# A change to a kernel

A Trainium2 kernel in Tile. Each change is traced through the code before it is run; then its result is given, and at the end why.

## The inputs

From the reference program:

~~~python
D_MODEL = 1024
BATCH = 1
SEQ = 2048
DEPTH = 2
GRID_W = 64
CTX_LEN = 256
EPS = 1e-6
ROPE_THETA = 10000.0
Q_BLOCK = 128
A_HEADS = 8
A_NOPE = 64
A_ROPE = 32
A_V = 64
A_QK = A_NOPE + A_ROPE
KV_LORA = 256
Q_LORA = 768
A_WIDTH = A_HEADS * A_V
B_HEADS = 4
B_DK = 64
B_DV = 128
B_KW = B_HEADS * B_DK
B_WIDTH = B_HEADS * B_DV
GATE_RANK = 16
GATE_TAU = 16.0
CHUNK = 64
C_HEADS = 16
C_HD = 64
C_WIDTH = C_HEADS * C_HD
WIN_ROWS = 8
WIN_COLS = 16
EVEN_SPLITS = (Q_LORA, KV_LORA, A_ROPE, A_WIDTH, B_KW, B_KW, B_WIDTH, 2 * GATE_RANK, B_WIDTH)
EVEN_IN = sum(EVEN_SPLITS)
ODD_IN = 4 * C_WIDTH
N_EVEN = (DEPTH + 1) // 2
N_ODD = DEPTH // 2
kernel_name = "hybrid_mla_gla_natten_prefix_dit"
_drawn_inputs = setup_inputs
def setup_inputs(seed: int = 0) -> dict:
    key = jax.random.key(seed)
    ks = jax.random.split(key, 23)
    D = D_MODEL
    def normal(i, shape, s=1.0):
        return s * jax.random.normal(ks[i], shape, jnp.float32)
    def gain(i, shape):
        return 1.0 + normal(i, shape, 0.05)
    return {
        "x": normal(0, (BATCH, SEQ, D)),
        "c": normal(1, (BATCH, D)),
        "ctx": normal(2, (BATCH, CTX_LEN, D)),
        "c_ctx": normal(3, (D,)),
        "norm_g": gain(4, (DEPTH, D)),
        "ada_w": normal(5, (DEPTH, D, 3 * D), 0.5 * D ** -0.5),
        "ada_b": normal(6, (DEPTH, 3 * D), 0.02),
        "ev_w_in": normal(7, (N_EVEN, D, EVEN_IN), D ** -0.5),
        "ev_q_norm": gain(8, (N_EVEN, Q_LORA)),
        "ev_w_uq": normal(9, (N_EVEN, Q_LORA, A_HEADS * A_QK), Q_LORA ** -0.5),
        "ev_kv_norm": gain(10, (N_EVEN, KV_LORA)),
        "ev_w_ukv": normal(11, (N_EVEN, KV_LORA, A_HEADS * (A_NOPE + A_V)), KV_LORA ** -0.5),
        "ev_q_gain": gain(12, (N_EVEN, A_QK)),
        "ev_k_gain": gain(13, (N_EVEN, A_QK)),
        "ev_gate_w": normal(14, (N_EVEN, 2, GATE_RANK, B_KW), GATE_RANK ** -0.5),
        "ev_gate_b": normal(15, (N_EVEN, 2, B_KW), 0.1),
        "ev_gla_norm": gain(16, (N_EVEN, B_WIDTH)),
        "ev_w_out": normal(17, (N_EVEN, A_WIDTH + B_WIDTH, D), (A_WIDTH + B_WIDTH) ** -0.5),
        "od_w_in": normal(18, (N_ODD, D, ODD_IN), D ** -0.5),
        "od_q_gain": gain(19, (N_ODD, C_HD)),
        "od_k_gain": gain(20, (N_ODD, C_HD)),
        "od_rpb": normal(21, (N_ODD, C_HEADS, 2 * WIN_ROWS - 1, 2 * WIN_COLS - 1), 0.1),
        "od_w_out": normal(22, (N_ODD, C_WIDTH, D), C_WIDTH ** -0.5),
    }
def setup_inputs(seed=0):
    import zlib
    import numpy as np
    out = dict(_drawn_inputs(seed))
    spreads = {}
    factors = {'ctx': 3.381,
     'norm_g': 4.144,
     'ada_b': 3.806,
     'ev_q_norm': 8.0,
     'ev_w_uq': 6.519,
     'ev_kv_norm': 8.0,
     'ev_q_gain': 8.0,
     'ev_k_gain': 8.0,
     'ev_gate_b': 8.0,
     'ev_gla_norm': 7.983,
     'od_q_gain': 8.0,
     'od_k_gain': 8.0,
     'od_rpb': 8.0}
    for name, (base, spread) in spreads.items():
        noise = np.random.default_rng([zlib.crc32(name.encode()), seed]).standard_normal(out[name].shape)
        drawn = base * np.exp(spread * noise) if base else spread * noise
        out[name] = jnp.asarray(drawn.astype(out[name].dtype))
    for name, factor in factors.items():
        out[name] = (out[name] * factor).astype(out[name].dtype)
    return out
~~~

## The kernel

This version passes the check below. Parts that the changes do not touch are left out, as marked.

~~~python
import numpy as np
from contextlib import ExitStack
import concourse.bacc as _bacc
import concourse.bass as bass
import concourse.tile as tile
from concourse import mybir
from concourse.bass_utils import run_bass_kernel_spmd
from concourse.masks import make_identity
F32 = mybir.dt.float32
F32R = mybir.dt.float32r
AF = mybir.ActivationFunctionType
ALU = mybir.AluOpType
AX = mybir.AxisListType
PSUM = bass.MemoryType.PSUM
P = 128
D = 1024
KD = D // P
SEQ = 2048
CTX = 256
T = SEQ + CTX
NT = T // P
NCT = CTX // P
# ... lines 23 to 37 left out
    n, w, _ = AXES[ax]
# ... lines 39 to 55 left out
def pieces(kind, ax, g, a, n):
    blocks, u = BLOCKS[kind][ax], AXES[ax][2]
    out = []
    for p in range(n):
# ... lines 60 to 62 left out
        else:
            out.append([p, i, 1])
    return out
Q_TABLE = [(g, c, *rect("q", g, c)[0], *rect("q", g, c)[1]) for g in (0, 1, 3) for c in (0, 1, 3)]
class Kern:
    HALF = slice(0, 512), slice(512, D)
    def __init__(self, tc, nc, ins, scr):
# ... lines 70 to 75 stand in the diff
        return es.enter_context(self.tc.tile_pool(name=name, bufs=bufs, space=space, **kw))
    def tl(self, pool, shape, tag, dt=F32, bufs=None):
        self.n += 1
        kw = {} if bufs is None else {"bufs": bufs}
        return pool.tile(shape, dt, tag=tag, name=f"{tag}_{self.n}", **kw)
    def act(self, out, in_, func=AF.Copy, **kw):
        return self.nc.scalar.activation(out, in_, func, **kw)
    def load(self, out, in_):
        with self.tc.issue_after(self.chain.ins) if self.chain else ExitStack():
            self.chain = self.nc.sync.dma_start(out, in_)
        return self.chain
    def mm3(self, out, lhs, rhs, ks, start=True, stop=True):
        lh, ll = lhs
# ... lines 89 to 94 left out
    def mm3_steps(self, out, lhs, rhs, ks, start=True, stop=True):
        lh, ll = lhs
        rh, rl = rhs
        n = len(ks)
        for j, k in enumerate(ks):
            self.nc.tensor.matmul(out, lh(k), rh(k), start=start and j == 0, stop=False)
            self.nc.tensor.matmul(out, lh(k), rl(k), start=False, stop=False)
            yield self.nc.tensor.matmul(out, ll(k), rh(k), start=False, stop=stop and j == n - 1)
    def weave(self, main, side, ratio, lag, head=0):
        due, done, over = -float(head * ratio), [], 0.0
        while True:
            with ExitStack() as es:
                n = len(done) - lag - 1 + int(over)
                if n >= 0:
                    es.enter_context(self.tc.issue_after(done[min(n, len(done) - 1)].ins))
                if next(main, self) is self:
                    break
            self.pump()
            due += ratio
            while due >= 1:
                due -= 1
                r = next(side, None)
                if r is None:
                    over += 1
                else:
                    done.append(r)
        for _ in side:
            pass
    def held(self, steps):
        while True:
            with self.tc.issue_after(self.evicted.ins):
                if next(steps, self) is self:
                    return
            yield
# ... lines 129 to 134 left out
    def turn(self, n):
        while n and self.later:
            if next(self.later[0], self) is self:
                self.later.pop(0)
            else:
                n -= 1
    def drain(self):
        while self.ahead:
            for _ in self.ahead.pop(0):
                pass
    @staticmethod
    def cells(tiles, js, keep=lambda t, j: True, head=2, tail=2):
        n = len(tiles)
        groups = [tiles[:head]] + [[t] for t in tiles[head : n - tail]] + [tiles[n - tail :]]
        return [(t, j) for g in groups for j in js for t in g if keep(t, j)]
    def stream(self, cells, hT, cell, prep, done=None):
        last = {}
        for n, (t, j) in enumerate(cells):
            last["t", t] = last["j", j] = n
        tiles = list(dict.fromkeys(t for t, _ in cells))
        for t in tiles[: self.hbufs]:
            if t not in hT:
                hT[t] = prep(t)
        for n, (t, j) in enumerate(cells):
            yield from cell(t, j)
            if last["j", j] == n and done:
                done(j)
            if last["t", t] == n:
                i = tiles.index(t) + self.hbufs
                if i < len(tiles) and tiles[i] not in hT:
                    del hT[t]
                    hT[tiles[i]] = prep(tiles[i])
# ... lines 167 to 171 left out
    def consts(self, es):
# ... lines 173 to 175 left out
        self.ident = self.tl(cp, [P, P], "ident")
# ... lines 177 to 189 left out
        self.act(th[:], cond[:], AF.Tanh, scale=0.5)
        nc.vector.scalar_tensor_tensor(out=th[:], in0=th[:], scalar=1.0, in1=cond[:], op0=ALU.add, op1=ALU.mult)
        nc.vector.tensor_scalar(out=self.condT[:], in0=th[:], scalar1=0.5, scalar2=None, op0=ALU.mult)
        self.pick = self.tl(cp, [P, 2, 2], "pick")
        nc.gpsimd.memset(self.pick[:], 0.0)
        for c in range(2):
            nc.gpsimd.memset(self.pick[:, c, c : c + 1], 1.0)
# ... lines 197 to 202 stand in the diff
        nc.sync.dma_start(bias[:], self.i["ada_bc"])
        wide = self.tl(sp, [P, KD, 64], "cond64", bufs=1)
        nc.gpsimd.memset(wide[:], 0.0)
        nc.vector.tensor_copy(wide[:, :, :2], self.condT[:])
        sel = self.tl(sp, [P, 2], "adasel", bufs=1)
        nc.vector.tensor_tensor(out=sel[:], in0=self.ident[:, :2], in1=self.ident[:, 64:66], op=ALU.add)
        for n, b in enumerate((0, 2, 1, 3)):
            ps = self.tl(pp, [P, 512], tags[0], bufs=2)
            for hf in range(2):
                w = self.tl(sp, [P, 4, 512], "adaw", bufs=8)
                nc.sync.dma_start(w[:], self.i["ada_w"][0, :, b, hf * 4 : hf * 4 + 4, :])
                for k in range(4):
                    r = slice((k % 2) * 64, (k % 2) * 64 + 64)
                    nc.tensor.matmul(ps[r, :], wide[:, hf * 4 + k, :], w[:, k, :], start=hf == 0 and k < 2, stop=hf == 1 and k > 1)
            row = self.tl(sp, [P, 512], "adarow", bufs=2)
            self.act(row[:], ps[:])
            pt = self.tl(pp, [P, 512], tags[1], bufs=2)
# ... lines 220 to 249 left out
    def ada_row(self, l, b, ps, sp, pp, tag):
# ... lines 251 to 253 left out
        row = br
        nc.vector.tensor_tensor(out=row[:], in0=ps[:2, :], in1=br[:], op=ALU.add)
        if b < 4:
            pt = self.tl(pp, [P, 512], tag, bufs=2)
# ... lines 258 to 270 left out
    def prep_pool(self, es, name, side, bufs, wbufs):
        self.prp = self.pool(es, name, bufs=2, side=side, reuse_waits="tile")
        self.hbufs, self.wbufs = bufs, wbufs
    def prep(self, l, t, src, pp, tag, last=None, xp=None):
        parts = None if l else self.parts()
        return self.modulate(l, t, *self.transposed(t, src, pp, tag, xp, parts), last)
    def parts(self):
        return [self.tl(self.prp, [P, KD, P], "h" + z, F32R, bufs=self.hbufs) for z in ("hi", "lo")]
    def transposed(self, t, src, pp, tag, xp, parts):
        nc, sp = self.nc, self.prp
# ... lines 281 to 284 left out
        ps = [self.tl(pp, [P, 4, P], tag[0], bufs=tag[1]) for _ in range(2)]
        if parts:
            self.act(parts[1][:].rearrange("p k t -> p (k t)"), x[:], AF.Square, accum_out=ss[:, 0:1])
            self.rpow(ss[:, 1:2], ss[:, 0:1], 1.0 / D, EPS)
            nc.vector.tensor_scalar(out=x[:], in0=x[:], scalar1=ss[:, 1:2], scalar2=None, op0=ALU.mult)
        else:
            for g in range(2):
                self.act(ps[g][:].rearrange("p k t -> p (k t)"), x[:, self.HALF[g]], AF.Square, accum_out=ss[:, g : g + 1])
            nc.gpsimd.tensor_scalar(out=ss[:, 1:2], in0=ss[:, 0:1], scalar1=ss[:, 1:2], scalar2=EPS * D, op0=ALU.add, op1=ALU.add)
            nc.gpsimd.tensor_tensor(out=ss[:, 1:2], in0=ss[:, 1:2], in1=self.mhalf[:, :1], op=ALU.pow)
            nc.vector.tensor_scalar(out=x[:], in0=x[:], scalar1=ss[:, 1:2], scalar2=D ** 0.5, op0=ALU.mult, op1=ALU.mult)
        for k in range(KD):
            nc.tensor.transpose(ps[k // 4][:, k % 4, :], x[:, k * P : k * P + P], self.ident[:])
        return x, ps, parts
    def modulate(self, l, t, x, ps, parts, last=None):
        nc = self.nc
        hi, lo = last or parts or self.parts()
        if last:
            lo = self.tl(self.prp, [P, D], "x", F32R, bufs=1)[:].rearrange("p (k t) -> p k t", k=KD)
        c = 1 if t < NCT else 0
        h = x[:].rearrange("p (k t) -> p k t", k=KD)
        for g in range(2):
            s = slice(g * 4, g * 4 + 4)
            half = ps[g][:] if last else h[:, s, :]
            for k in range(4):
                b = g * 4 + k
                self.act(half[:, k, :], ps[g][:, k, :], AF.Identity, scale=self.modA[l][:, b, c : c + 1], bias=self.modB[l][:, b, c : c + 1])
            nc.vector.tensor_copy(hi[:, s, :], half)
            nc.vector.tensor_tensor(out=lo[:, s, :], in0=half, in1=hi[:, s, :], op=ALU.subtract)
        if last:
            for n, y in enumerate((hi, lo)):
                nc.scalar.dma_start(self.HL[n], y.rearrange("p k t -> p (k t)").bitcast(F32))
        elif l == 0 or t < NT - 3:
            nc.scalar.dma_start(self.H[l, t], x[:])
        return hi, lo
    def reload(self, l, t):
        nc, sp = self.nc, self.prp
        if (l, t) == (1, NT - 1):
            parts = self.parts()
            for n, y in enumerate(parts):
                nc.sync.dma_start(y[:].rearrange("p k t -> p (k t)").bitcast(F32), self.HL[n])
            return parts
        x = self.tl(sp, [P, D], "x", bufs=1)
        nc.sync.dma_start(x[:], self.H[l, t])
        h = x[:].rearrange("p (k t) -> p k t", k=KD)
        hi = self.tl(sp, [P, KD, P], "hhi", F32R, bufs=self.hbufs)
        lo = self.tl(sp, [P, KD, P], "hlo", F32R, bufs=self.hbufs)
        self.act(hi[:], h)
        nc.vector.tensor_tensor(out=lo[:], in0=h, in1=hi[:], op=ALU.subtract)
        return hi, lo
    def split_w(self, *a, **kw):
        d = {}
        for _ in self.split_steps(d, 0, *a, **kw):
            pass
        return d[0]
    def split_steps(self, dst, key, wp, src, K, cols, tag, step, rows=None, stage=None, place=None, after=None):
        nc = self.nc
        sp, bufs, width = stage or (self.prp, self.wbufs, cols)
        if place is None:
            place = [self.tl(wp, [P, K, cols], tag + z, F32R, bufs=1) for z in "hl"]
        hi, lo = dst[key] = place
# ... lines 346 to 362 left out
    def even_latent(self, ws, wrest, kept):
# ... lines 364 to 369 left out
        with ExitStack() as es:
            pp = self.pool(es, "epA", bufs=2, space=PSUM, reuse_waits="tile")
            px = ("px", 2)
            hT, lat, nat, win = {}, {}, {}, {}
            with ExitStack() as es2:
                st = self.pool(es2, "adaS", side="left", reuse_waits="tile")
# ... lines 376 to 502 left out
            def fin(t):
                qn, kn = nat.pop(t)
                for z, (src, da, dc) in enumerate(((qn, self.QA, self.QC), (kn, self.KA, self.KC))):
                    col = 2 * z + (0 if t < NCT else 1)
                    for h2 in range(2):
# ... lines 508 to 519 left out
                        hs, ts = slice(h2 * 4, h2 * 4 + 4), slice(t * P, t * P + P)
# ... lines 521 to 527 left out
            ada = self.ada_steps([(0, 4), (0, 5)] + [(1, b) for b in range(6)], sp, pp, "tp")
            def first(t, j):
# ... lines 530 to 536 left out
            ahead = (_ for j in (2, 3, 4) for _ in self.rest_steps(wrest, j, ws, f"W{j - 2}"))
            for s in range(NT + 2):
# ... lines 539 to 548 left out
                for f, d in ((up, 1), (fin, 2)):
                    if s >= NT - 1:
                        for _ in zip(range(3), ahead):
                            pass
                        if f == fin and s >= NT:
                            first(NT - 1, s - NT + 2)
                            first(NT - 2, s - NT + 2)
                    if 0 <= s - d < NT:
                        f(s - d)
    REST = [512, 512, 352, 352, 352]
    def rest_steps(self, dst, j, wp, tag):
# ... lines 560 to 565 stand in the diff
        self.x1 = self.scr("x1", (T, D), F32)
        with ExitStack() as es:
            wp = self.pool(es, "ewB", side="left", reuse_waits="tile")
# ... lines 569 to 574 stand in the diff
                w = self.REST[j]
                ps = self.tl(pp, [P, 512], "gm")
                yield from self.mm3_steps(ps[:, :w], (lambda k: hi[:, k, :], lambda k: lo[:, k, :]),
                                          (lambda k: wh[:, k, :], lambda k: wl[:, k, :]), range(KD))
                u = self.tl(sp, [P, 512], "u", bufs=4)
                if j < 2:
                    self.evicted = self.last_tanh = self.act(u[:], ps[:], AF.Tanh, scale=0.5)
                    nc.vector.scalar_tensor_tensor(out=u[:], in0=u[:], scalar=1.0, in1=ps[:], op0=ALU.add, op1=ALU.mult)
                else:
                    self.evicted = self.act(u[:, :w], ps[:, :w])
                if j == 0:
                    pt = self.tl(pp, [P, 4, P], "tp", bufs=1)
# ... lines 587 to 591 left out
                elif j == 1:
                    st = nc.gpsimd.dma_start(self.Un[t, :, 1056:], u[:])
# ... lines 594 to 597 left out
            cells = self.cells(list(range(NT))[::-1], (2, 3, 4, 0, 1), lambda t, j: j not in (2, 3) or t < NT - 2)
            gemms = self.stream(cells, hT, cell, lambda t: self.reload(0, t))
            def maxes():
                for h in range(A_HEADS):
# ... lines 602 to 606 left out
                    for t in range(NT):
# ... lines 608 to 612 left out
                        for n, k0 in enumerate(range(0, lim, 512)):
                            w = min(512, lim - k0)
                            ps = self.tl(pp, [P, 512], "mx", bufs=5)
# ... lines 616 to 620 left out
                    ps = self.tl(pp, [P, 512], "mx", bufs=5)
                    mm = nc.tensor.transpose(ps[:NT, :P], mc[:], self.ident[:])
                    r = self.tl(sp, [P, P], "mr", F32R, bufs=1)
                    self.act(r[:NT], ps[:NT, :P], AF.Copy, scale=-1.0)
# ... lines 625 to 630 stand in the diff
    def gla(self, gp, gs, g1, gd, pp, tag, spare):
        nc = self.nc
        g = nc.gpsimd
        H = 4
        self.gQ = self.scr("gQ", (NT, P, 512), F32)
        self.gO = self.scr("gO", (NT, P, 512), F32)
        raw = self.tl(gs, [P, 512], "ge")
        nc.sync.dma_start(raw[:97], self.i["gate_w"])
        nc.sync.dma_start(raw[97:98], self.i["gate_w"][96:97])
# ... lines 640 to 652 left out
        bank = lambda: self.tl(pp, [P, 512], tag, bufs=2)
        z4 = lambda a: a.rearrange("p (h z d) -> p h z d", z=2, h=H)
        low, us, logs, tiles, turned, scores, rows = {}, {}, {}, {}, {}, {}, {}
        def fetch(c):
            if c >= NT:
                return
            u = self.tl(gs, [P, 32], "glr")
            nc.sync.dma_start(u[:], self.Un[c, :, 1024:1056])
            u3 = low[c] = self.tl(gs, [P, 3, 32], "gu3")
            g.tensor_copy(u3[:], u[:].unsqueeze(1).to_broadcast([P, 3, 32]))
# ... lines 663 to 715 left out
        def turn(c):
            qt, kt = tiles[c][2:]
            qT = self.tl(gs, [P, H, P], "gqT")
            kT = self.tl(g1, [P, H, P], "gkT", bufs=1)
            for dst, src, sc in ((qT, qt, 0.125), (kT, kt, 1.0)):
                ps = bank()
                for h in range(H):
                    self.woven = nc.tensor.transpose(ps[:, h * P : h * P + P], src[:, h * P : h * P + P], self.ident[:])
                self.act(dst[:].rearrange("p h t -> p (h t)"), ps[:], AF.Copy, scale=sc)
            nc.sync.dma_start(self.gQ[c], qT[:].rearrange("p h t -> p (h t)"))
            turned[c] = qT, kT
# ... lines 727 to 865 left out
    def finish(self, av, dacc, zt, dst, w, ap, pp, tag, lnp=None, bufs=(1, 2), out=None):
# ... lines 867 to 883 left out
    def even_attention(self, ap, pp, side):
# ... lines 885 to 887 left out
        W = TT * P
# ... lines 889 to 893 left out
        K, L, V = {}, {}, {}
        dma = lambda out, in_: nc.sync.dma_start(out.bitcast(F32), in_)
        def parts(j, p):
            return ((0, W // 2), (W // 2, W)) if j + p == 0 else ((0, W),)
# ... lines 898 to 919 left out
        def load(*gens):
            for g in gens:
                for _ in g:
                    pass
# ... lines 924 to 935 left out
        pend, late, O, sums = [], [], {}, {}
# ... lines 937 to 953 left out
        def place(kinds, mm, *marks):
            nonlocal want
            if want not in kinds:
                return mm
            self.woven = mm
            with ExitStack() as es:
                for x in (mm, *marks):
                    es.enter_context(self.tc.issue_after(x.ins))
                want = next(side, None)
            return self.woven
# ... lines 964 to 992 left out
        early, mm, added = {}, None, None
        for j in range(4):
# ... lines 995 to 1007 left out
            for nb, (q0, w, kts) in enumerate(blocks):
                if nb in early:
                    Q = early.pop(nb)
# ... lines 1011 to 1051 left out
        for _ in side:
# ... lines 1053 to 1057 left out
    def even_mix(self, e1, win, hT):
        nc = self.nc
        self.RT = self.scr("RT", (KD, P, T), F32)
        with ExitStack() as es:
# ... lines 1062 to 1070 left out
                def unit(place=None):
                    u = len(w)
                    if raw:
                        if u < 2:
                            x = self.tl(g1, [P, 1024], "gu", F32R)
                            place = x[:, :512], x[:, 512:1024]
                        elif u < 13:
                            place = [self.tl(q, [P, 512], t, F32R, bufs=1)[:] for q, t in places[2 * u - 4 : 2 * u - 2]]
                        else:
                            place = [self.tl(pre["ld"], [P, 512], "wo" + z, F32R)[:] for z in "hl"]
                        self.split_unit(w, u, raw.pop(), place)
                        u += 1
                    if u < 2 * KD - 1:
                        raw.append(self.load_unit(u, self.tl(g1, [P, 512], "gG", bufs=2)))
# ... lines 1085 to 1109 left out
            ws = [self.pool(e1, "owS", side="left", reuse_waits="tile")]
# ... lines 1111 to 1113 left out
        ws.append(self.pool(e1, "owT", side="left", reuse_waits="tile"))
# ... lines 1115 to 1120 left out
        hi, lo = place
# ... lines 1122 to 1132 left out
    def project_steps(self, hi, lo, x, g, w, bank, y, dst, ks=range(KD), split=KD):
        nc = self.nc
        ps, runs = {}, [(n, 0, split) for n in range(2)] + [(n, split, KD) for n in range(2)] if split < KD else [(n, 0, KD) for n in range(2)]
# ... lines 1136 to 1151 left out
    H4 = KD // 2
    def weight_sums(self, a, b, t1, t2, t3):
        dif = lambda o, x, y: self.nc.vector.tensor_tensor(out=o, in0=x, in1=y, op=ALU.subtract)
# ... lines 1155 to 1165 left out
        lo, hi = slice(0, self.H4), slice(self.H4, KD)
        tt = lambda o, x, y, op: self.nc.vector.tensor_tensor(out=o, in0=x, in1=y, op=op)
# ... lines 1168 to 1191 left out
        self.done = result(W, s1, 0, 0)
        yield
        prod(U, part(h["B"], 0), w["T3"], False)
        self.done = result(U, s5, 1, 1)
        yield
        prod(V, h["S4"], w["B22"], False)
        self.done = result(V, u2, 0, 1)
        yield
        prod(U, part(h["B"], 1), w["T4"], False)
        self.done = result(U, None, 1, 0)
# ... lines 1202 to 1211 left out
    def even_output(self, w, sp, pp, pre, win, hT, ws):
        nc, h4, ld, prp = self.nc, self.H4, pre["ld"], self.prp
# ... lines 1214 to 1218 left out
        bank = lambda: self.tl(pp, [P, 512], "pj", bufs=4)
        parts = lambda: [self.tl(sp, [P, KD, P], "pr" + c, F32R)[:] for c in "hl"]
        plain = lambda k0, n: [[x[:, 0, :] for x in w[k, n]] for k in range(k0, k0 + h4)]
# ... lines 1222 to 1236 left out
        late, sums = [], weights7()
# ... lines 1238 to 1248 left out
        for _ in sums:
# ... lines 1250 to 1261 left out
        def result(t):
            def f(ps, x, row, n):
                x, done = self.pair_result(ps, x, gates[0][:, self.HALF[n]], y)
# ... lines 1265 to 1267 left out
        ops, self.mm = pair(PLAIN), None
# ... lines 1269 to 1273 left out
        ahead = self.od_steps(win, 2, ws, lambda: self.done)
        for t in range(PLAIN, NT - 2, 2):
            end = t + 4 == NT
            if not end:
                ops = pair(t + 2)
# ... lines 1279 to 1291 left out
        for _ in ahead:
            pass
        ahead = self.od_steps(win, 3, ws, lambda: self.done)
# ... lines 1295 to 1308 left out
    def od_steps(self, dst, j, ws, after=None):
        n = self.OD_PLACE[j]
        return self.split_steps(dst, j, ws[n // 2], self.i["w_od"][:, j], KD, 512, f"w{n}", 1, after=after)
    def odd_qk(self, ws, win, hT):
        nc = self.nc
        self.V1c = self.scr("V1c", (2, P, NCT, 512), F32)
        self.V1 = self.scr("V1", (2, SEQ, 512), F32)
        self.Q1 = self.scr("Q1", (2, 8, P, SEQ), F32)
        self.K1 = self.scr("K1", (8, P, T), F32)
        self.K1t = self.scr("K1t", (2, 8, P, T), F32)
        with ExitStack() as es:
# ... lines 1320 to 1324 left out
            self.later += [self.od_steps(win, j, ws, lambda: self.done) for j in (0, 1)]
            pend, kt = [], {}
            prep = lambda t, last=None: self.prep(1, t, self.x1, pp, ("px", 2), last, (sp, "hx") if t == 2 else None)
            def cell(t, j):
                if (t, j) == (NT - 3, 3):
                    hT[NT - 1] = prep(NT - 1, [self.tl(sp, [P, KD, P], "hx", F32R, bufs=1)[:], None])
                hi, lo = hT[t]
                wh, wl = win[j]
                ps = self.tl(pp, [P, 8, 64], "gm", bufs=3)
                steps = self.mm3_steps(ps[:], (lambda k: hi[:, k, :], lambda k: lo[:, k, :]),
                                       (lambda k: wh[:, k, :], lambda k: wl[:, k, :]), range(KD))
                for n, _ in enumerate(steps):
                    if n == 5 and pend and (len(pend) > 1 or j == 4):
                        fin(*pend.pop(0))
                    yield
                if j == 4:
                    n = self.tl(sp, [P, 512], "onat", bufs=3)
                    self.done = self.act(n[:], ps[:].rearrange("p h d -> p (h d)"))
                    self.store_v(t, 0, n)
                    self.turn(3)
# ... lines 1345 to 1355 left out
            def fin(t, j, n):
# ... lines 1357 to 1376 left out
                g, r0 = divmod(2 * (t - NCT), 8)
# ... lines 1378 to 1380 left out
                for r in range(2):
                    oh, ol = (x[:].rearrange("p i (c b r) -> p i r c b", c=4, r=8)[:, :, r0 + r] for x in kt[j])
                    self.act(oh, view(ps, 2)[:, :, r], AF.Copy, scale=qkg[:, z : z + 1])
                    nc.vector.scalar_tensor_tensor(out=ol, in0=view(ps, 2)[:, :, r], scalar=qkg[:, z : z + 1],
                                                   in1=view(hi, 2)[:, :, r], op0=ALU.mult, op1=ALU.subtract)
                if r0 == 6:
                    store_k(kt.pop(j), j0, CTX + g * 512, 512)
# ... lines 1388 to 1395 stand in the diff
                pass
# ... lines 1397 to 1402 stand in the diff
        if t < NCT:
            self.nc.gpsimd.dma_start(self.V1c[f, :, t, :], v[:])
            return
        g, a = divmod(2 * (t - NCT), 8)
        for r in range(2):
            self.nc.gpsimd.dma_start(self.V1[f].rearrange("(q a) d -> a q d", a=8)[a + r, g * 64 : g * 64 + 64, :], v[r * 64 : r * 64 + 64])
    def odd_vz(self, ws, win, hT):
# ... lines 1410 to 1449 stand in the diff
                    nc.vector.memset(z[64 - i * 64 : 128 - i * 64].bitcast(F32), 0.0)
            def row(h, mc):
                pt = self.tl(pp, [P, 512], "mx", bufs=5)
                nc.tensor.transpose(pt[:16, :P], mc[:], self.ident[:])
                r = self.tl(mp, [P, P], "mr", F32R, bufs=1)
                self.act(r[:16], pt[:16, :P], AF.Copy, scale=-1.0)
# ... lines 1456 to 1458 left out
            tabs, kind = {}, (0, 1, 1, 3)
            def table(h, g):
# ... lines 1461 to 1466 stand in the diff
                    with self.tc.issue_after(self.wload.ins):
# ... lines 1468 to 1485 stand in the diff
                        if c % 2 == 1:
                            nc.vector.tensor_reduce(out=m[:, R - 1 : R + 1, 0], in_=pc[:], axis=AX.X, op=ALU.max)
                        (r0, nr), (c0, w) = rect("q", g, c)
                        ps = self.tl(pp, [P, 512], "mx", bufs=5)
                        a, n, d = even(c0, w)
# ... lines 1491 to 1513 stand in the diff
        NR, NC = (len(b) for b in BLOCKS["k"])
        with ExitStack() as es:
            self.ln_exp(self.last_tanh, es)
            gp, rp, fp, ep, mp, pad, *sets, lp = pools
            pp = self.pool(es, "oaPS", bufs=2, space=PSUM, reuse_waits="tile")
            units = [("l", n, 0) for n in range(16)]
            for n, at in enumerate((0, 3, 8, 14)):
                units[at:at] = [("c", n, u) for u in range(2)]
            both = lambda: self.tl(pp, [P, 2, 512], "st", bufs=2)
            halves = []
            def bank():
                if not halves:
                    ps = both()
                    halves.extend([ps[:, 0], ps[:, 1]])
                return halves.pop(0)
# ... lines 1529 to 1540 left out
            def part(name, j):
                src, n, w = {"q": (self.Q1, j, SEQ), "k": (self.K1t, j, T)}[name]
# ... lines 1543 to 1549 left out
            def values(j):
                V = self.tl(sets[j % 2], [P, NT, P], "ov", bufs=1)
# ... lines 1552 to 1555 left out
            def table(j):
                tab = self.tl(sets[j % 2], [P, 2, NR, NC], "tab", bufs=1)
                self.load(tab[:], self.i["rpb_k"][2 * j : 2 * j + 2].rearrange("i p (r c) -> p i r c", r=NR))
                return tab
# ... lines 1560 to 1566 left out
            def sums(acc, bb, n=1):
# ... lines 1568 to 1647 left out
            def split():
                for k in range(KD):
                    for n in range(2):
                        hi, lo = wout[k, n]
                        self.project_split(raw[k][:, n * 512 : n * 512 + 512], hi, lo)
                        wout[k, n] = [x.unsqueeze(1) for x in (hi, lo)]
                        yield
# ... lines 1655 to 1778 left out
            def parts(t, r):
                hi, lo = two((t + 1) % 2)
                self.project_split(r[:], hi, lo)
                return hi, lo
# ... lines 1783 to 1879 left out
    def build(self, es, out):
        self.out = out
        self.consts(es)
        with ExitStack() as e0:
            self.prep_pool(e0, "prp0", "right", 2, 2)
            ws = self.pool(e0, "ewS", side="left", reuse_waits="tile")
# ... lines 1886 to 1909 left out
    row = np.zeros((2, 32), np.float32)
# ... lines 1911 to 1913 left out
        row[z] = g[64:]
# ... lines 1915 to 1924 left out
    parts = [r[:, :, :512], r[:, :, 1568:], r[:, :, 512:864], r[:, :, 864:1216], r[:, :, 1216:1568]]
# ... lines 1926 to 1942 left out
    for kind in "kq":
        off, bad = [], []
        for ax, (_, w, u) in enumerate(AXES):
# ... lines 1946 to 1967 left out
    ins = {k: nc.dram_tensor(k, v.shape, mybir.dt.from_np(v.dtype), kind="ExternalInput").ap() for k, v in arrays.items()}
    out = nc.dram_tensor("out_0_dram", (1, SEQ, D), F32, kind="ExternalOutput").ap()
    with tile.TileContext(nc, schedule_with_timeline_sim=True) as tc:
        scr = lambda name, shape, dt: nc.dram_tensor(name, shape, dt, kind="Internal").ap()
# ... lines 1972 to 1975 left out
~~~

## The check

Each version is built for the chip and then run in the instruction-level simulator with its race detector on. The run must end, and the outputs must be finite and agree with the reference within bounds. A version can fail by a data race, a semaphore race, a deadlock, NaN or inf, wrong values, a read of memory that it has not written, or a refusal by the build. The simulator fills memory that was never written with NaN and refuses most reads of bytes that still belong to an earlier tile. Tile gives a tile its slot at its first write; tiles of one tag take their slots in the order in which the code first writes them, while other ready work may be reordered; a deadlock over slots is found when the kernel is built. The race detector takes semaphore waits and drains, with what follows from them, as order. Queue order serves between TensorE's matmuls and transposes, except in the row-tile case below; on another engine it does not order a compute instruction's write after an earlier compute instruction's read, whatever the distance. It also counts as data races, when nothing orders them, two engines on one PSUM bank and 32-partition quadrant, reads included; two matmuls from different row tiles of one tiling mode into one bank and quadrant; and two Pool instructions in which different Q7 cores both read or both write the same 16 partitions, the cores being counted from each operand's start partition. A wait on an engine's compute instruction covers its earlier compute instructions. Most reads of SBUF or PSUM bytes last written under another tensor's name are refused, padding included.

## Change 1, to the kernel above

~~~diff
--- before.py
+++ after.py
@@ -70,6 +70,7 @@
         self.tc, self.nc, self.i, self.scr = tc, nc, ins, scr
         self.n = 0
         self.ahead, self.later, self.calls, self.chain = [], [], 0, None
+        self.pw = {}
     def pool(self, es, name, bufs=1, space=None, **kw):
         if space is None:
             return es.enter_context(self.tc.tile_pool(name=name, bufs=bufs, **kw))
@@ -197,6 +198,7 @@
         self.gates = self.scr("gates", (2, 2, D), F32)
         self.H = self.scr("H", (2, NT, P, D), F32)
         self.HL = self.scr("HL", (2, P, D), F32)
+        self.Tw = self.scr("Tw", (7, P, 2, self.H4, 512), F32)
     def ada_first(self, sp, pp, tags):
         nc = self.nc
         bias = self.tl(sp, [P, 2, KD], "adabc", bufs=1)
@@ -560,6 +562,41 @@
         o, w = sum(self.REST[:j]), self.REST[j]
         src = self.i["w_rest"][:, KD * o : KD * (o + w)].rearrange("p (k c) -> p k c", k=KD)
         return self.split_steps(dst, j, wp, src, KD, w, tag, 2)
+    def sum_steps(self, sp):
+        nc, g = self.nc, self.nc.gpsimd
+        dif = lambda o, x, y: g.tensor_tensor(out=o[:], in0=x[:], in1=y[:], op=ALU.subtract)
+        for k in range(self.H4):
+            for c in (slice(0, 256), slice(256, 512)):
+                def load(name, n, kk):
+                    x = self.tl(sp, [P, 256], "ts" + name, bufs=1)
+                    nc.sync.dma_start(x[:], self.i["w_od"][:, 6 + n, kk, c])
+                    return x
+                def split(n, x):
+                    y = self.tl(sp, [P, 2, 256], "tsp", F32R, bufs=2)
+                    self.act(y[:, 0, :], x[:])
+                    dif(y[:, 1:2, :].rearrange("p z c -> p (z c)"), x, y[:, 0:1, :].rearrange("p z c -> p (z c)"))
+                    g.dma_start(self.Tw[n, :, :, k, c], y[:].bitcast(F32))
+                u0, u1, v1 = load("a", 0, k), load("b", 1, k), load("c", 1, k + self.H4)
+                yield
+                split(0, u0)
+                yield
+                dif(u0, u1, u0)
+                yield
+                split(1, u0)
+                yield
+                dif(u1, v1, u1)
+                split(5, v1)
+                yield
+                split(4, u1)
+                dif(v1, v1, u0)
+                v0 = load("a", 0, k + self.H4)
+                yield
+                split(2, v1)
+                yield
+                split(3, v0)
+                dif(v0, v0, v1)
+                yield
+                split(6, v0)
     def even_rest(self, ws, win, hT):
         nc = self.nc
         self.zaT = self.scr("zaT", (4, P, T), F32)
@@ -569,6 +606,7 @@
             sp = self.pool(es, "esB", bufs=2, side="left", reuse_waits="tile")
             pp = self.pool(es, "epB", bufs=2, space=PSUM, reuse_waits="tile")
             self.ahead += [self.held(self.rest_steps(win, 0, ws, "WU")), self.held(self.rest_steps(win, 1, wp, "wr1"))]
+            self.ahead.append(self.held(self.sum_steps(sp)))
             def cell(t, j):
                 hi, lo = hT[t]
                 wh, wl = win[j]
@@ -625,6 +663,7 @@
                     nc.gpsimd.dma_start(self.QM[h].rearrange("(t p) -> t p", p=P), r[:NT].bitcast(F32))
                     yield mm
             self.weave(gemms, maxes(), 1.06, 30, 20)
+            self.drain()
     @staticmethod
     def back_order():
         return list(range(NCT - 1, -1, -1)) + list(range(NT - 1, NCT - 1, -1))
@@ -1388,8 +1427,9 @@
             def store_k(parts, j0, o, w):
                 for u, x in enumerate(parts):
                     nc.gpsimd.dma_start(self.K1t[u, j0 : j0 + 4, :, o : o + w].rearrange("j p t -> p j t"), x[:].bitcast(F32))
-            nxt = {2: 4, 3: 5, 0: 6, 1: 7}
-            done = lambda j: j in nxt and self.later.append(self.od_steps(win, nxt[j], ws, lambda: self.done))
+            nxt = {2: lambda: self.od_steps(win, 4, ws, lambda: self.done), 3: lambda: self.od_steps(win, 5, ws, lambda: self.done),
+                   0: lambda: self.gate_weights((0, 1), ws), 1: lambda: self.gate_weights((2, 3), ws)}
+            done = lambda j: j in nxt and self.later.append(nxt[j]())
             cells = self.cells(list(range(NT - 3)), (2, 3, 0, 1), lambda t, j: j > 1 or t >= NCT, 1, 0)
             cells += [(t, j) for t in range(NT - 3, NT) for j in (2, 3)] + [(t, j) for j in (0, 1, 4) for t in range(NT - 3, NT)]
             for _ in self.stream(cells, hT, cell, prep, done):
@@ -1397,6 +1437,13 @@
             del hT[NT - 1]
             while pend:
                 fin(*pend.pop(0))
+    PARTS = ["w2h", "w2l", "w3h", "w3l", "w0h", "w1h", "w1l"]
+    def gate_weights(self, parts, ws):
+        for i in parts:
+            x = self.pw[i] = self.tl(ws[int(self.PARTS[i][1]) // 2], [P, 2, self.H4, 512], self.PARTS[i], F32R, bufs=1)
+            self.wload = self.nc.sync.dma_start(x[:].bitcast(F32), self.Tw[i])
+            for _ in range(6):
+                yield
     def by_tile(self, out, in_):
         self.act(out.rearrange("d (c r b) -> d r c b", c=4, r=8), in_.rearrange("d (r c b) -> d r c b", r=8, c=4))
     def store_v(self, t, f, v):
@@ -1410,40 +1457,146 @@
         nc = self.nc
         self.z1 = self.scr("z1", (KD, P, SEQ), F32)
         self.M1 = self.scr("M1", (16, SEQ), F32)
-        place, width = {}, {0: 0, 1: 0, 3: 0}
+        spot, width = {}, {0: 0, 1: 0, 3: 0}
         for g, c, _, nr, _, nk in Q_TABLE:
-            place[g, c] = width[g]
+            spot[g, c] = width[g]
             width[g] += nr * nk
         start = {0: 0, 1: width[0], 3: width[0] + width[1]}
         with ExitStack() as es:
             sp = self.pool(es, "osB", bufs=2, side="left", reuse_waits="tile")
             mp = self.pool(es, "omB", bufs=2, side="left", reuse_waits="tile")
             pp = self.pool(es, "opB", bufs=2, space=PSUM, reuse_waits="tile")
+            again, used, units = 100, [0], list(range(NCT, NT, 2))
+            place = lambda: self.tl(sp, [P, 512], "ovz", bufs=4)[:]
+            def bank():
+                used[0] += 1
+                return self.tl(pp, [P, 512], f"sv{used[0] % 3}", bufs=1)[:]
             def cell(t, j):
                 hi, lo = hT[t]
                 wh, wl = win[j]
-                ps = self.tl(pp, [P, 512], "gm")
-                yield from self.mm3_steps(ps[:], (lambda k: hi[:, k, :], lambda k: lo[:, k, :]),
+                ps = bank()
+                yield from self.mm3_steps(ps, (lambda k: hi[:, k, :], lambda k: lo[:, k, :]),
                                           (lambda k: wh[:, k, :], lambda k: wl[:, k, :]), range(KD))
-                n = self.tl(sp, [P, 512], "ovz", bufs=3)
-                if j < 6:
-                    self.done = self.act(n[:], ps[:])
-                    self.store_v(t, j - 4, n)
-                    self.turn(3)
+                t %= again
+                n = place()
+                self.done = self.act(n, ps)
+                self.store_v(t, j - 4, n)
+                if j == 5 and t >= NCT:
+                    o = (t - NCT) * P
+                    nc.scalar.dma_start(self.out[o : o + P, :], self.x1[CTX + o : CTX + o + P, :])
+                self.turn(3)
+            ops, raw, due = [], {}, []
+            def fetch(n, name):
+                if n < len(units):
+                    row, z = {"a": 0, "b": 1}[name[0]], int(name[1])
+                    src = self.H[1, units[n] + row].rearrange("p (z c) -> z p c", z=2)[z]
+                    nc.sync.dma_start(raw[name][n % len(raw[name])], src)
+            def operand(n, i):
+                for x in due:
+                    fetch(*x)
+                due.clear()
+                if n >= len(units):
                     return
-                self.done = self.last_tanh = self.act(n[:], ps[:], AF.Tanh, scale=0.5)
-                self.turn(3)
-                nc.vector.scalar_tensor_tensor(out=n[:], in0=n[:], scalar=1.0, in1=ps[:], op0=ALU.add, op1=ALU.mult)
-                pt = self.tl(pp, [P, 4, P], "tp", bufs=1)
+                r = {name: places[n % len(places)] for name, places in raw.items()}
+                tt = lambda o, x, y, op: nc.gpsimd.tensor_tensor(out=o, in0=x, in1=y, op=op)
+                if i == 1:
+                    tt(r["s"], r["b0"], r["b1"], ALU.add)
+                elif i == 2:
+                    tt(r["s"], r["s"], r["a0"], ALU.subtract)
+                elif i == 4:
+                    tt(r["b0"], r["a0"], r["b0"], ALU.subtract)
+                elif i == 5:
+                    tt(r["a1"], r["a1"], r["s"], ALU.subtract)
+                x = r[("a0", "s", "s", "a1", "b0", "a1", "b1")[i]].rearrange("p (k t) -> p k t", k=self.H4)
+                hi, lo = ops[i]
+                self.act(hi, x)
+                tt(lo, x, hi, ALU.subtract)
+                due.extend((n + len(raw[name]), name) for name in {4: ("a0", "b0"), 5: ("a1",), 6: ("b1",)}.get(i, ()))
+            def first_operands():
+                x = self.tl(ws[0], [P, 4, 2, self.H4, P], "w0l", F32R, bufs=1)
+                ops.extend([x[:, i, z] for z in range(2)] for i in range(4))
+                for name in ("a0", "b0", "b1"):
+                    raw[name] = [self.tl(self.prp, [P, 512], "wraw", bufs=3)[:]]
+                raw["a1"] = [self.tl(mp, [P, 512], "mraw", bufs=1)[:]]
+                raw["s"] = [place()]
+                for name in ("a0", "b0", "b1", "a1"):
+                    fetch(0, name)
+                    yield
+                for _ in range(4):
+                    yield
                 for i in range(4):
-                    nc.tensor.transpose(pt[:, i, :], n[:, i * P : i * P + P], self.ident[:])
-                z = self.tl(sp, [P, 4, P], "ozt", bufs=1)
-                self.act(z[:], pt[:])
-                o = (t - NCT) * P
-                st = nc.scalar.dma_start(self.z1[(j - 6) * 4 : (j - 6) * 4 + 4, :, o : o + P].rearrange("j p t -> p j t"), z[:])
-                if j == 7:
-                    with self.tc.issue_after(st.ins):
-                        nc.scalar.dma_start(self.out[o : o + P, :], self.x1[CTX + o : CTX + o + P, :])
+                    operand(0, i)
+                    for _ in range(3):
+                        yield
+            def last_operands():
+                for tag in ("hhi", "hlo", "hhi"):
+                    x = self.tl(self.prp, [P, 2, self.H4, P], tag, F32R, bufs=2)
+                    ops.append([x[:, z] for z in range(2)])
+                for i in range(4, 7):
+                    operand(0, i)
+                x = self.tl(self.prp, [P, 2, 512], "x", bufs=1)
+                raw["s"] = [x[:, 0]]
+                raw["b1"].append(x[:, 1])
+                for x in due:
+                    fetch(1, x[1])
+                due.clear()
+                fetch(1, "b1")
+            def done(j):
+                if j == 4:
+                    self.later.append(self.gate_weights((4,), ws))
+                    self.later.append(first_operands())
+                else:
+                    self.turn(100)
+                    for _ in self.gate_weights((5, 6), ws):
+                        pass
+                    last_operands()
+            turned, zt = [], []
+            def gate(t, c, ps, x):
+                if x is not None:
+                    nc.vector.tensor_tensor(out=x, in0=ps, in1=x, op=ALU.add)
+                y, n = ps if x is None else x, zt[len(turned) % 2]
+                self.done = self.last_tanh = self.act(n, y, AF.Tanh, scale=0.5)
+                nc.vector.scalar_tensor_tensor(out=n, in0=n, scalar=1.0, in1=y, op0=ALU.add, op1=ALU.mult)
+                turned.append((t, c, n, place() if x is None else x))
+            def flip():
+                for m, (t, c, n, z) in enumerate(turned):
+                    if n is None:
+                        continue
+                    pt = self.tl(pp, [P, 4, P], "mx", bufs=5)
+                    for i in range(4):
+                        nc.tensor.transpose(pt[:, i, :], n[:, i * P : i * P + P], self.ident[:])
+                    z = z.rearrange("p (i t) -> p i t", i=4)
+                    self.act(z, pt[:])
+                    o = (t - NCT) * P
+                    nc.scalar.dma_start(self.z1[c * 4 : c * 4 + 4, :, o : o + P].rearrange("j p t -> p j t"), z)
+                    turned[m] = t, c, None, None
+            def unit(n):
+                banks, kept = [bank() for _ in range(3)], {}
+                used[0] -= 2
+                for i, m in enumerate((0, 1, 0, 2, 0, 1, 0)):
+                    ps, w, op = banks[m], self.pw[i], ops[i]
+                    for k in range(self.H4):
+                        for e, (x, y) in enumerate(((0, 0), (0, 1), (1, 0))):
+                            mm = nc.tensor.matmul(ps, op[x][:, k, :], w[:, y, k, :], start=i in (0, 1, 3) and k == 0 and e == 0,
+                                                  stop=k == self.H4 - 1 and e == 2, skip_group_check=True)
+                        yield mm
+                    if i < 3:
+                        kept[(3, 4, 5)[i]] = x = place()
+                        self.done = self.act(x, ps)
+                    else:
+                        row, c = {3: (0, 0), 4: (1, 1), 5: (0, 1), 6: (1, 0)}[i]
+                        gate(units[n] + row, c, ps, kept.pop(i, None))
+                    operand(n + 1, i)
+            def gemms(plain):
+                yield from plain
+                x = self.tl(self.prp, [P, 2, 512], "hlo", bufs=2)
+                zt.extend(x[:, n] for n in range(2))
+                for n in range(len(units)):
+                    for step, mm in enumerate(unit(n)):
+                        if step % 4 == 3:
+                            flip()
+                        yield mm
+                flip()
             zq = [[self.tl(mp, [P, 512], f"mz{i}{a}", F32R, bufs=1) for a in range(2)] for i in range(2)]
             for i in range(2):
                 for z in zq[i]:
@@ -1461,6 +1614,17 @@
                 if h < 16:
                     tabs[g] = self.tl(mp, [P, width[g]], f"mtab{g}", bufs=1)
                     nc.sync.dma_start(tabs[g][:], self.i["rpb_q"][h, :, start[g] : start[g] + width[g]])
+            asked = {}
+            def ask(n):
+                if n < 64:
+                    h, g = divmod(n, 4)
+                    b = h % 2 * 64
+                    q = asked[n] = self.tl(mp, [P, 512], "mq", F32R, bufs=2)
+                    nc.sync.dma_start(q[b : b + 64].bitcast(F32), self.Q1[0, h // 2, b : b + 64, g * 512 : g * 512 + 512])
+            def turn_q(n):
+                if n < 64:
+                    b = n // 4 % 2 * 64
+                    self.by_tile(zq[n // 4 % 2][n % 2][b : b + 64], asked.pop(n)[b : b + 64])
             def maxes():
                 for h in range(16):
                     j, b = h // 2, (h % 2) * 64
@@ -1468,18 +1632,20 @@
                         if b == 0:
                             k = self.tl(mp, [P, T], "mk", F32R, bufs=2)
                             nc.sync.dma_start(k[:].bitcast(F32), self.K1[j])
-                        for g in ((0, 1, 3) if h == 0 else (3,)):
-                            table(h, g)
+                        if h == 0:
+                            for g in (0, 1, 3):
+                                table(h, g)
+                            ask(0)
+                            ask(1)
+                            turn_q(0)
                     m = self.tl(mp, [P, 16, 2], "mm")
                     kl = k[:, CTX:].rearrange("d (r c) -> d r c", r=32)
                     for R in range(16):
                         g, c = divmod(R, 4)
                         if c == 0:
-                            q = self.tl(mp, [P, 512], "mq", F32R, bufs=1)
-                            nc.sync.dma_start(q[b : b + 64].bitcast(F32), self.Q1[0, j, b : b + 64, g * 512 : g * 512 + 512])
-                            zt = zq[h % 2][g % 2]
-                            self.by_tile(zt[b : b + 64], q[b : b + 64])
-                        lh = zt[:, c * P : c * P + P]
+                            ask(4 * h + g + 2)
+                            turn_q(4 * h + g + 1)
+                        lh = zq[h % 2][g % 2][:, c * P : c * P + P]
                         if c % 2 == 0:
                             pc = self.tl(pp, [P, 2, CTX], "mx", bufs=5)
                         nc.tensor.matmul(pc[:, c % 2, :], lh, k[:, :CTX], start=True, stop=True)
@@ -1491,23 +1657,26 @@
                         ps = ps[:, : nr * n].rearrange("p (r c) -> p r c", r=nr)
                         mm = nc.tensor.matmul(ps, lh, kl[:, r0 : r0 + nr, a : a + n], start=True, stop=True)
                         ps = ps[:, :, d : d + w]
-                        o = place[kind[g], kind[c]]
+                        o = spot[kind[g], kind[c]]
                         tb = tabs[kind[g]][:, o : o + nr * w].rearrange("p (r c) -> p r c", r=nr)
                         nc.vector.tensor_tensor_reduce(out=ps, in0=ps, in1=tb, scale=1.0, scalar=-3e38, op0=ALU.add, op1=ALU.max,
                                                        accum_out=m[:, R, 1:2])
                         yield mm
-                        if R in (5, 13):
-                            table(h + 1, R // 8)
+                        if R in (8, 15):
+                            table(h + 1, R // 15)
+                        elif R == 3 and h:
+                            table(h, 3)
                         if R == 5 and h:
                             row(*turn)
                     mc = self.tl(mp, [P, 16], "mc", bufs=1)
                     nc.vector.tensor_reduce(out=mc[:], in_=m[:], axis=AX.X, op=ALU.max)
                     turn = (h, mc)
                 row(*turn)
-            first = [NT - 3, NT - 2, NT - 1]
-            cells = self.cells(first + list(range(NT - 3))[::-1], (4, 5, 6, 7), lambda t, j: (j > 4 or t < NT - 3) and (j < 6 or t >= NCT))
-            gemms = self.stream(cells, hT, cell, lambda t: self.reload(1, t))
-            self.weave(gemms, maxes(), 0.615, 15, 32)
+            last = 6
+            cells = [(t, 5) for t in range(NT - 3, NT)] + [(t, j) for t in range(NT - 4, last - 1, -1) for j in (4, 5)]
+            cells += [(t, 4) for t in range(last - 1, -1, -1)] + [(1, 5), (0, 5)] + [(again + t, 5) for t in range(2, last)]
+            plain = self.stream(cells, hT, cell, lambda t: self.reload(1, t % again), done)
+            self.weave(gemms(plain), maxes(), 0.65, 15, 32)
     def odd_attention(self, out, pools, left, wout):
         nc = self.nc
         self.RT1 = self.scr("RT1", (KD, P, SEQ), F32)
~~~

### Trace

**1. The hunks in order.**
- `__init__`: adds the dict `self.pw`.
- `consts`: adds the DRAM scratch `self.Tw`, shape (7, P, 2, H4=4, 512).
- `sum_steps`: fills `Tw` from `w_od` columns 6 and 7. Tags are `tsa`, `tsb`, `tsc` (bufs 1) and `tsp` (bufs 2).
- `even_rest`: queues `sum_steps` in `ahead`, with `self.drain()` after the weave.
- `odd_qk`: `nxt` now loads summed weights for 0 and 1 instead of splitting weights 6 and 7.
- `gate_weights`: loads `Tw[i]` into tags `w2h` to `w1l`.
- `odd_vz`: `place` is renamed `spot`. PSUM tags become `sv0..2` (one bank each), and `ovz` gets 4 slots. Gates 6 and 7 become seven products per pair of token tiles, with operands fetched from `self.H[1]`. New cell order.
- `maxes`: `mq` gets 2 slots with prefetch; the table loads move.

**2. `sum_steps`, first trip k=0, c=0:256.** With B11=u0, B12=u1, B22=v1, B21=v0:
- `split(0,u0)` stores B11 in Tw0.
- `dif(u0,u1,u0)` gives T1=B12−B11, stored in Tw1.
- `dif(u1,v1,u1)` gives T3=B22−B12, stored in Tw4.
- `split(5,v1)` stores B22.
- `dif(v1,v1,u0)` gives T2=B22−T1, stored in Tw2.
- v0=B21 goes to Tw3, and `dif(v0,v0,v1)` gives B21−T2 in Tw6.

Does the second `load("a", ...)` clash with u0? The `tsa` slot is single, and u0's last reader, `dif(v1, v1, u0)`, stands before that load, so the slot can be released. The next trip's `tsa` follows `split(6, v0)`. The subtractions run on Pool with SBUF operands only, on all 128 partitions, so each core keeps to its own 16. All 4×2 trips end because `self.drain()` exhausts `ahead`. All seven parts of `Tw` are therefore written before odd work starts.

**3. Weight slots.** One part is 2·4·512·4 = 16384 bytes, equal to K=8 × 512 × 4 of a split half. `PARTS` 0–1 take `w2*`, 2–3 take `w3*`, 4 takes `w0h`, and 5–6 take `w1*`. The `OD_PLACE` table is left out; the old replacement order 2→4, 3→5, 0→6, 1→7 fits these names. The operand tile on `w0l`, [P,4,2,4,128], is also 16384 bytes. Parts 5 and 6 are loaded by `done(5)`, after the last j=5 cell. That agrees.

**4. The algebra of `unit`.** Operands in order: a0=A11; s=b0+b1=S1; s−a0=S2; a1=A12; a0−b0=S3; a1−s=S4; b1=A22.
- Bank 0 after i=0 is A11·B11, kept for 3.
- Bank 1 after i=1 is S1·T1, kept for 4.
- Bank 0 after i=2 is P1+S2·T2, kept for 5.
- i=3 gives A12·B21 plus kept P1, which is C11.
- i=4 gives U3 plus S1·T1, which is C22.
- i=5 is S1·T1+S4·B22 plus U2, which is C12.
- i=6 is U3+A22·(B21−T2), which is C21.

The `(row, c)` map (0,0), (1,1), (0,1), (1,0) matches. `start` is true at i=0, 1 and 3, the first use of each bank. As the Trainium skill page on PSUM states, later matmuls without the flag add where the written bit is set. The ScalarE copies between do not change those bits.

**5. Banks.** `sv0..2` plus five `mx` make 8. `bank()` three times, then `used[0] -= 2`, moves the base by one. The next unit's bank 0 is the former bank 1, last read at i=5, which is free before i=6 ends. No slot cycle appears.

**6. `ovz`, 4 slots.** Plain cells have all four until `raw["s"]` is first written, in `operand(0, 1)` at the end of the last plain cell. In a unit there are three kept tiles plus the i=6 destination. Is that destination first written after the next unit's first kept tile? At step 3 of unit n+1, `flip()` runs before the yield, and `place()` for i=0 is written after it. Order holds, and the oldest kept tile was stored at the flip of i=4.

**7. Cells.** `tiles[:2]` are 15 and 16, expected resident from `odd_qk`. Tile 17 reloads from `HL`. Then come 14…6 for both columns, 5…0 for column 4, (1,5), (0,5), and 102…105 reduced by `t % again`. `reload(1, t)` reads `H[1, t]` only for t ≤ 14. Those are written in `modulate`.

**8. `fetch` is the new reader of `H`.** Lines: `units = list(range(NCT, NT, 2))`, which is [2, 4, 6, 8, 10, 12, 14, 16], and `src = self.H[1, units[n] + row]`. Which rows get written? The writer is `if last: ... self.HL[n]` / `elif l == 0 or t < NT - 3: nc.scalar.dma_start(self.H[l, t], x[:])`. With NT=18, l=1 stores only t=0…14.
- Unit 0 reads 2 and 3: written.
- Unit 3 reads 8 and 9: written.
- Unit 6 reads a from 14 and b from `H[1, 15]`.
- Unit 7 reads 16 and 17.

Tiles 15 and 16 fail `t < 15`. Tile 17 comes in with `last` and goes to `HL` as hi and lo. No hunk touches `modulate`, and the `consts` hunk adds only `Tw`. Does `fetch` special-case late tiles as `reload` does with `(l, t) == (1, NT - 1)`? It has no such branch; its only guard is `if n < len(units)`. In the printed lines nothing writes `H[1, 15..17]`, so `b0` and `b1` for unit 6 read never-written DRAM.

**9. How far it spreads.** `b1` holds two buffers, so unit 6's `b1` is fetched while unit 4 runs; `b0` follows during unit 5. Should the fetches go through, `tt(r["s"], r["b0"], r["b1"], ALU.add)` takes NaN fill, S1 and S2 become NaN, and `z1` for tiles 14 to 17 follows.

**10. `maxes`.** `ask(0)`, `ask(1)`, `turn_q(0)`; at R=0 `ask(2)` and `turn_q(1)`. Two `mq` slots suffice, since tile 0 is already turned. `tabs[0]` is replaced at R=8 after its use at R=0–3; `tabs[1]` at R=15 after R=4–11; `tabs[3]` at R=3 before R=12. These close.

**11. Weighing.** The schedule, the bank rotation and the algebra hold as traced. The certain fault is `fetch` reading `H[1, 15]`, `H[1, 16]` and `H[1, 17]`, which the stated condition in `modulate` never stores. It occurs on every schedule. Only an unseen writer in the omitted lines could rescue it. The forecast is a read of unwritten memory, first met with unit 6's `b1`; NaN further on would be its consequence.

Verdict before the run: it reads memory that it has not written, or goes out of bounds (chance of passing: 6 in 100).

### Result

The version produced NaN or inf.

~~~text
NonfiniteError: H has 65536 nan elements, 100%
~~~

## Trying a fix

Step 8 found it: 65536 is 128 × 512, one half row set that `fetch` reads from never-stored `H[1, 15]` or later. Tiles 15 to 17 need storing. Separately, `last_operands` fetches unit 1's `b1` twice and never unit 2's.

~~~diff
--- before.py
+++ after.py
@@ -317,5 +317,5 @@
             for n, y in enumerate((hi, lo)):
                 nc.scalar.dma_start(self.HL[n], y.rearrange("p k t -> p (k t)").bitcast(F32))
-        elif l == 0 or t < NT - 3:
+        else:
             nc.scalar.dma_start(self.H[l, t], x[:])
         return hi, lo
@@ -1435,7 +1435,12 @@
             for _ in self.stream(cells, hT, cell, prep, done):
                 pass
-            del hT[NT - 1]
+            hi, lo = hT.pop(NT - 1)
             while pend:
                 fin(*pend.pop(0))
+            for n in range(2):
+                s = slice(n * 4, n * 4 + 4)
+                y = self.tl(sp, [P, 512], "onat", bufs=3)
+                nc.vector.tensor_tensor(out=y[:].rearrange("p (k t) -> p k t", k=4), in0=hi[:, s, :], in1=lo[:, s, :], op=ALU.add)
+                nc.scalar.dma_start(self.H[1, NT - 1][:, self.HALF[n]], y[:])
     PARTS = ["w2h", "w2l", "w3h", "w3l", "w0h", "w1h", "w1l"]
     def gate_weights(self, parts, ws):
@@ -1541,5 +1546,5 @@
                     fetch(1, x[1])
                 due.clear()
-                fetch(1, "b1")
+                fetch(2, "b1")
             def done(j):
                 if j == 4:
~~~

Tiles 15 and 16 are stored from `x`, and tile 17 as `hi + lo` through existing `onat` slots, so every row fetched exists and no space is added. Slot 0 of `b1` now gets unit 2's tile instead of keeping unit 0's. The risks are the longer life of the single `x` slot and a hidden race in the new product schedule. A pass is likelier than not. Chance of passing: 77 in 100.

The patched version passed the check.

The patch cures the fault: the run confirms that all rows of `H[1]` that `fetch` reads are stored first. The `b1` correction agrees with the code, but no run tested it alone. The change is kept whole. Tile 17's gate products now start from the sum `hi + lo`. The two parts are not new there, since before the change these products used the same two parts from `HL`. The single `x` slot waits for two more stores, and for the two additions that read tile 17's `lo`. The patched version was not run on a chip.

## Why change 1 failed

The deciding rule is that a DRAM scratch row must be written before it is read. It comes from the check, which fills unwritten memory with NaN; the code shows which rows are never stored.

Before the change `reload` was the only printed layer-1 reader of `H`. Tiles 15 and 16 stayed resident and 17 came from `HL`, so the narrow guard left no gap.

The first bad read is likely unit 6's `b1`: `operand(4, 6)` queues `(6, "b1")`, and `operand(5, 0)` issues it during unit 4.

A chip is harmed too: the code shows that it would multiply whatever that DRAM held (not run).

The trace in hindsight. The forecast before the first run named the true cause, which step 8 decided; the run reported that unwritten read as NaN.
- Step 9, "`b0` follows during unit 5": false. `operand(5, 4)` queues it and `operand(5, 5)` fetches it, both in unit 4.
- Step 9, "`z1` for tiles 14 to 17 follows": too much. Tile 14's C11 uses only a0 and a1, so that half stays finite.
- Step 11, "The schedule, the bank rotation and the algebra hold as traced": false for the schedule. `for x in due` fetches `(1, "b1")`, and `fetch(1, "b1")` repeats it, so unit 2 would use unit 0's `b1`. This was findable.

The result settles that no unseen line had written the block that was read. Step 3 leaned on the omitted `OD_PLACE`, step 7 on tiles 15 and 16 being resident.

To carry over. When a change adds a new reader of a DRAM scratch tensor, list the indices that it reads against the guard on the store. With prefetch over several buffers, also list which unit each buffer's fetch serves, so that none is fetched twice or skipped.
